# A change to a kernel

A Trainium2 kernel in raw Bass. Each change is traced through the code before it is run; then its result is given, and at the end why.

## The inputs

From the reference program:

~~~python
D_MODEL = 1024
BATCH = 1
SEQ = 256
DEPTH = 2
GRID_W = 64
CTX_LEN = 256
EPS = 1e-6
NEG_INF = -1e30
NA_HEADS = 8
NA_HEAD_DIM = 64
NA_WIDTH = NA_HEADS * NA_HEAD_DIM
NA_KH = 8
NA_KW = 16
SGU_GROUPS = 8
SGU_WIDTH = D_MODEL - NA_WIDTH
SGU_GROUP_DIM = SGU_WIDTH // SGU_GROUPS
SGU_CHUNK = 128
HYB_IN = 3 * NA_WIDTH + 2 * SGU_WIDTH
RET_HEADS = 8
RET_QK_DIM = D_MODEL // RET_HEADS
RET_V_DIM = 2 * RET_QK_DIM
RET_QK_WIDTH = RET_HEADS * RET_QK_DIM
RET_V_WIDTH = RET_HEADS * RET_V_DIM
RET_CHUNK = 128
RET_IN = 2 * RET_QK_WIDTH + 2 * RET_V_WIDTH
ROPE_BASE = 10000.0
D_FF = 2816
CONV_W = 3
N_EVEN = (DEPTH + 1) // 2
N_ODD = DEPTH // 2
N_META = 16
A_HEADS = 4
A_WIDTH = D_MODEL
A_HEAD_DIM = A_WIDTH // A_HEADS
A_CHUNK = 64
B_WIDTH = D_MODEL
B_BLOCKS = 8
B_BLOCK_DIM = B_WIDTH // B_BLOCKS
B_CONV = 4
LRU_C = 8.0
C_HEADS = D_MODEL // 128
C_QK_DIM = D_MODEL // (2 * C_HEADS)
C_V_DIM = 2 * C_QK_DIM
ROT_DIM = C_QK_DIM // 4
ROPE_THETA = 500000.0
Q_BLOCK = 128
def setup_inputs(seed=0):
    out = dict(first_inputs(seed))
    for name, value in second_inputs(seed + 1).items():
        if name != "x":
            out[name + "_2"] = value
    return out
def setup_inputs(seed=0):
    import zlib
    import numpy as np
    out = dict(_drawn_inputs(seed))
    spreads = {}
    factors = {'na_rpb': 21.572,
     'ffn_conv_b': 3.295,
     'lru_conv_b_2': 3.748,
     'lru_b_r_2': 64.0,
     'lru_b_i_2': 63.764,
     'c_lambda_2': 8.0,
     'c_subln_2': 3.688}
    for name, (base, spread) in spreads.items():
        noise = np.random.default_rng([zlib.crc32(name.encode()), seed]).standard_normal(out[name].shape)
        drawn = base * np.exp(spread * noise) if base else spread * noise
        out[name] = __import__('jax').numpy.asarray(drawn.astype(out[name].dtype))
    for name, factor in factors.items():
        out[name] = (out[name] * factor).astype(out[name].dtype)
    return out
~~~

## The kernel

This version passes the check below. Parts that the changes do not touch are left out, as marked.

~~~python
from contextlib import ExitStack
import math
import numpy as np
import concourse.bass as bass
from concourse import mybir
F32 = mybir.dt.float32
F32R = mybir.dt.float32r
ALU = mybir.AluOpType
ACT = mybir.ActivationFunctionType
AX = mybir.AxisListType
P = 128
D = 1024
DC = D // P
SEQ = 256
CTX = 256
META = 16
T1 = CTX + SEQ
# ... lines 18 to 29 left out
    at, n = {}, 0
# ... lines 31 to 36 left out
        at[name] = n
# ... lines 38 to 74 left out
    half, before = {"act": 0, "dve": 0}, None
    for p in projections:
        p.slot0, p.tile0, p.freed0 = slot, tile, freed[p.freed_by]
        owner += [(p.freed_by, p.freed0 + s + 1) for s in range(p.n)]
        p.bank_of = [owner[slot + s - 2] if slot + s >= 2 else None for s in range(min(2, p.n))]
        p.solo_of, p.halves = [], []
        before = before if p.solo else None
        for s in range(p.n if p.solo else 0):
            p.solo_of.append(before or owner[(slot + s - 1) // 2 * 2])
            half[p.freed_by] += 1
            p.halves.append(half[p.freed_by])
            before = (p.freed_by, half[p.freed_by], freed[p.freed_by] + s + 1)
        slot, tile = slot + p.n, tile + p.n * p.tiles
        freed[p.freed_by] += p.n
        p.last = False
        p.next = None
        p.peel = p.freed0 < 2 or p.name in ("ffn0_in0", "mlp0_in0")
    for p, q in zip(projections, projections[1:]):
        p.next = q
    return {p.name: p for p in projections}
class Step:
    def __init__(self, p, i, b):
        self.p, self.i, self.b = p, i, b
        self.s = b if i is None else 2 * i + b
    def parity(self, ahead=0):
        return (self.p.slot0 + self.b + ahead) % 2
    def turn(self, ahead=0):
        n = (self.p.slot0 + self.b + ahead) // 2
        return n if self.i is None else self.i + n
    def tile(self, c):
        return self.p.tile0 + self.s * self.p.tiles + c + 1
def each_slot(eng, p, body, peel=False, after=None):
    if after:
        for s in range(p.n):
            body(Step(p, None, s))
            after(s)
        return
    first = min(2, p.n) if p.peel or peel else 0
    pairs = (p.n - 1 - first) // 2
    if pairs < 2:
        pairs = 0
    for s in range(first):
        body(Step(p, None, s))
    if pairs:
        with eng.Fori(0, pairs) as i:
            for b in range(2):
                body(Step(p, i, first + b))
    for s in range(first + 2 * pairs, p.n):
        body(Step(p, None, s))
def stack_kernel(nc, t, out, layers):
    proj = _number(layers)
    ctx = ExitStack()
    with ctx:
        base = 16512
        def at(name, shape, offset, dt=F32):
            assert offset + 4 * int(np.prod(shape[1:])) <= 229344 - base, name
            return nc.alloc_sbuf_tensor_at(name, shape, dt, offset=base + offset)
        KB = 1024
        w_raw = at("w_raw", [P, 2, SLOT], 0)
        w_hi = at("w_hi", [P, 2, SLOT], 16 * KB, F32R)
        w_lo = at("w_lo", [P, 2, SLOT], 32 * KB, F32R)
        X = at("X", [P, DC, T1], 48 * KB)
        HB = 4352 * 4
        h0 = 64 * KB
        c0 = h0 + 2 * HB
        at_const = [c0]
        def const(name, shape):
            t = at(name, shape, at_const[0])
            at_const[0] += (4 * int(np.prod(shape[1:])) + 31) // 32 * 32
            return t
        vec = const("vec", [P, NVEC])
        ident = const("ident", [P, P])
        ones = const("ones", [P, P])
        swap_ret = const("swap_ret", [P, P])
        swap_c = const("swap_c", [P, P])
        head_sel = const("head_sel", [P, 4, P])
        one_row = const("one_row", [P, T2])
        rope_ret = const("rope_ret", [P, 2, SEQ])
        cvec = at("cvec", [P, DC, 62], at_const[0])
        rope_c = const("rope_c", [P, 2, T2])
        dist = const("dist", [P, SEQ])
# ... lines 156 to 165 stand in the diff
        sq_acc = at("sq_acc", [P, T1], nt0 + 12 * KB)
        sq = at("sq", [P, 2, T1], nt0 + 2 * KB)
        root = at("root", [P, T1], nt0 + 6 * KB)
        rstd = at("rstd", [P, T1], nt0 + 8 * KB)
        nt = at("nt", [P, 2, T1], nt0 + 10 * KB)
        n32 = at("n32", [P, 2, T1], nt0 + 14 * KB)
# ... lines 172 to 178 stand in the diff
        rstd2 = at("rstd2", [P, T2], A + 92 * KB)
        sq4 = at("sq4", [P, 2, T2], A + 53 * KB)
        root4 = at("root4", [P, T2], A + 58 * KB)
        last = at("last", [P, DC, SEQ], h0)
        F_hi = {T1: at("Fhi512", [P, FFH, T1], A + 16 * KB, F32R), SEQ: at("Fhi256", [P, FFH, SEQ], A + 16 * KB, F32R),
                T2: at("Fhi272", [P, MLH, T2], A + 16 * KB, F32R)}
        F_lo = {T1: at("Flo512", [P, FFH, T1], A + 38 * KB, F32R), SEQ: at("Flo256", [P, FFH, SEQ], A + 38 * KB, F32R),
                T2: at("Flo272", [P, MLH, T2], A + 38 * KB, F32R)}
        cgu = at("cgu", [P, 2, 2, T1], A + 60 * KB)
        sg = at("sg", [P, 2, T1], A + 68 * KB)
        hid = at("hid", [P, 2, T1], A + 72 * KB)
        hid2 = at("hid2", [P, 2, 2, T2], A + 72 * KB)
        g_sb = at("g_sb", [P, 4, T1], A + 16 * KB)
        u_sb = at("u_sb", [P, 4, T1], A + 52 * KB)
        v_sb = at("v_sb", [P, 4, 512], A)
        k_sb = at("k_sb", [P, 4, T1], A + 24 * KB)
        q_sb = at("q_sb", [P, 4, T1], A + 32 * KB)
        rpb = at("rpb", [P, 8, 6, GRID_W], A + 40 * KB)
        sgu_w = at("sgu_w", [P, 8, P], A + 52 * KB)
        sgu_b = at("sgu_b", [P, 4, P], A + 56 * KB)
        gT = at("gT", [P, 4, 512], A + 62 * KB)
        sgu_x = at("sgu_x", [P, 512], A + 70 * KB)
        s_sb = at("s_sb", [P, 2, 2, T1], A + 8 * KB)
        pT = at("pT", [P, 2, 2, 4, SEQ], A + 60 * KB)
        SG_hi, SG_lo = at("SGhi", [P, 4, T1], A + 16 * KB, F32R), at("SGlo", [P, 4, T1], A + 52 * KB, F32R)
        AT_hi, AT_lo = at("AThi", [P, 4, T1], A + 32 * KB, F32R), at("ATlo", [P, 4, T1], A + 24 * KB, F32R)
        rk = at("rk", [P, 8, T1], A)
        ro = at("ro", [P, 8, 2, SEQ], A)
        rv = at("rv", [P, 4, 2048], A + 16 * KB)
        rv_out = at("rv_out", [P, 4, 2048], A + 16 * KB, F32R)
        r_ctx = at("r_ctx", [P, 2, SEQ], A + 88 * KB)
        rq = at("rq", [P, 8, SEQ], A + 48 * KB)
        rg = at("rg", [P, 16, SEQ], A + 56 * KB)
        r_dist = at("r_dist", [P, 2, 2, SEQ], A + 72 * KB)
        r_dec = [at(f"r_dec{i}", [P, 4, SEQ], A + (76 + 4 * i) * KB) for i in range(2)]
        r_rope = at("r_rope", [P, 2, 2, SEQ], A + 80 * KB)
        r_e = at("r_e", [P, 2, SEQ], A + 84 * KB)
        r_rs = at("r_rs", [P, 2, SEQ], A + 86 * KB)
        r_sq = at("r_sq", [P, 2, SEQ], A + 90 * KB)
        qk = at("qk", [P, 16, T2], A)
        AB_hi, AB_lo = at("ABhi", [P, 8, T2], A, F32R), at("ABlo", [P, 8, T2], A + 8 * 4 * T2, F32R)
        vF = at("vF", [P, 8, T2], A + 17 * KB)
        og = at("og", [P, 8, T2], A + 26 * KB)
        xb = at("xb", [P, 8, T2], A + 35 * KB)
        gate = at("gate", [P, 8, T2], A + 44 * KB)
        vT = at("vT", [P, 3, D], A + 53 * KB)
        l_t1 = at("l_t1", [P, 2, T2], A + 78 * KB - 256)
        IF = at("IF", [P, 12, T2], A + 65 * KB)
        c_mask = at("c_mask", [P, 2, T2], A + 80 * KB)
        lru_w = at("lru_w", [P, 2, 8, P], A + 84 * KB)
        m0, m1 = h0 + 8 * 4 * T2, h0 + HB + 8 * 4 * T2
        m_Dk = at("m_Dk", [P, 3, T2], m0)
        m_P = at("m_P", [P, 3, T2], m0 + 12 * T2)
        m_E = at("m_E", [P, T2], m0 + 24 * T2)
        m_ad = at("m_ad", [P, T2], m0 + 28 * T2)
        m_h = at("m_h", [P, 2, T2], m1)
        m_sqr = at("m_sqr", [P, 2, T2], m1 + 8 * T2)
        m_rt = at("m_rt", [P, 2, T2], m1 + 16 * T2)
        l_e2 = at("l_e2", [P, 2, T2], m1 + 24 * T2)
        cq = at("cq", [P, 8, T2], A)
        ck = at("ck", [P, 8, T2], A + 9 * KB)
        cvF = at("cvF", [P, 8, T2], A + 18 * KB)
        cvT = at("cvT", [P, 3, D], A + 27 * KB)
        c_sb = at("c_sb", [P, 3, 2, T2], A + 39 * KB)
        cP = at("cP", [P, 2, 3, SEQ], A + 46 * KB)
        c_rope = at("c_rope", [P, 2, 2, T2], A + 53 * KB)
        co = at("co", [P, 4, SEQ], A + 58 * KB)
        csq = at("csq", [P, 2, SEQ], A + 62 * KB)
        crt = at("crt", [P, 4, SEQ], A + 64 * KB)
        c_table = at("c_table", [P, 2, T2], A + 69 * KB)
        wk = ctx.enter_context(nc.psum_tensor("wk", [P, 4, 512], F32))
        acc = ctx.enter_context(nc.psum_tensor("acc", [P, 4, 512], F32))
        sems = {}
        def sem(name):
            sems[name] = ctx.enter_context(nc.semaphore(name))
            return sems[name]
        w_loaded = [sem("w_loaded0"), sem("w_loaded1")]
        hi_done, lo_done = sem("w_hi_done"), sem("w_lo_done")
        acc_ready = sem("acc_ready")
        freed = {"act": sem("acc_freed_act"), "dve": sem("acc_freed_dve")}
# ... lines 259 to 438 left out
        def act_ada_pair(act, i):
# ... lines 440 to 442 left out
            act.activation(ada_rows[0][:, i % 2, :], wk[:, 1 + i % 2, 0:256], ACT.Copy).then_inc(ada_staged, 1)
        def act_ada(act, first, last):
            for s in range(first, last):
                n, a, b, _ = ada_group(s - ADA_FIRST)
                act.wait_ge(ada_used, s + 1)
                if s - ADA_FIRST == b - 1:
                    if n >= 1:
                        act.wait_ge(ada_done, ADA_PAIRS + n)
                    act.activation(ada_rows[1][:, 0, :], wk[:, 2, 0:256], ACT.Copy).then_inc(ada_staged, 1)
# ... lines 452 to 454 left out
        def pe_ada_first(pe):
            pe.wait_ge(s_cvec, 1)
            for i in range(ADA_PAIRS):
# ... lines 458 to 465 left out
                for c in range(2):
                    o = wk[:, 3, 0:32].rearrange("p (j x) -> p j x", j=2)[:, :, 4 * i + 2 * c:4 * i + 2 * c + 2]
                    mm = pe.matmul(o, ada_rows[0][:, i % 2, c * P:(c + 1) * P],
# ... lines 469 to 478 left out
        def pe_ada_close(pe, g):
# ... lines 480 to 483 left out
            for c in range(2):
                o = wk[:, 3, x:x + 4 * w].rearrange("p (j x) -> p j x", x=4)[:, :, 2 * c:2 * c + 2]
                mm = pe.matmul(o, ada_rows[1][:, 0, c * P:(c + 1) * P], V("pad", 0, 2 * w).rearrange("p (j s) -> p j s", s=2),
# ... lines 487 to 502 left out
        def dve_plain(dve, name, after=None):
# ... lines 504 to 586 left out
        def act_norm(act, j, meanwhile=None, between=None):
# ... lines 588 to 602 left out
            for c in range(DC):
# ... lines 604 to 611 left out
                act.activation(H_hi[n][:, c, 0:n], n32[:, c % 2, 0:n], ACT.Copy).then_inc(hhi_ready, 1)
        def dve_norm(dve, j, meanwhile=None):
# ... lines 614 to 619 left out
            def lo(c):
                dve.wait_ge(hhi_ready, DC * j + c + 1)
                dve.tensor_tensor(H_lo[n][:, c, 0:n], n32[:, c % 2, 0:n], H_hi[n][:, c, 0:n].bitcast(F32),
# ... lines 623 to 631 left out
        def act_scaled(act, j, c):
# ... lines 633 to 643 left out
            act.activation(H_hi[T2][:, c, 0:n], x, ACT.Identity, scale=NORMS[j][3](0, c)).then_inc(hhi_ready, 1)
        def dve_scaled(dve, j, c):
            n = WIDTH[j]
            dve.wait_ge(hhi_ready, DC * j + c + 1)
            dve.scalar_tensor_tensor(H_lo[T2][:, c, 0:n], X[:, c, T1 - n:T1], NORMS[j][3](0, c),
                                     H_hi[T2][:, c, 0:n].bitcast(F32), ALU.mult, ALU.subtract).then_inc(h_ready, 1)
# ... lines 650 to 694 left out
        def act_first_norm(act):
            def hi(i):
# ... lines 697 to 704 left out
                for c in (2 * i, 2 * i + 1):
                    act.wait_ge(n32_ctx, c + 1)
                    act.wait_ge(n32_ready, c + 1)
                    act.activation(H_hi[T1][:, c, :], n32[:, c % 2, :], ACT.Copy).then_inc(hhi_ready, 1)
# ... lines 709 to 725 left out
        def dve_first_norm(dve):
# ... lines 727 to 741 left out
            for i in range(4):
# ... lines 743 to 755 left out
                for c in (2 * i, 2 * i + 1):
                    dve.wait_ge(hhi_ready, c + 1)
                    dve.tensor_tensor(H_lo[T1][:, c, :], n32[:, c % 2, :], H_hi[T1][:, c, :].bitcast(F32),
# ... lines 759 to 849 left out
        def act_ffn_in(act, layer, half, after=None):
# ... lines 851 to 965 left out
        def pe_ffn(pe, layer, half, j, after_in=None, after_out=None):
            n = proj[ffn_name(layer, half, "in")].T
            f0 = (2 * layer + half) * FFH
            project(pe, ffn_name(layer, half, "in"), lambda k: H_hi[n][:, k, :], lambda k: H_lo[n][:, k, :],
# ... lines 970 to 1003 left out
        def dve_copy_tokens(dve, name, dst, after=None):
# ... lines 1005 to 1578 left out
        def dve_add(dve, name, after=None, meanwhile={}, scaled=None):
# ... lines 1580 to 1615 left out
        def pe_mlp(pe, layer, j):
            for half in range(2):
                g0 = (2 * layer + half) * MLH
                n = (T2, SEQ)[layer]
                project(pe, f"mlp{layer}_in{half}", lambda k: H_hi[T2][:, k, 0:n], lambda k: H_lo[T2][:, k, 0:n],
# ... lines 1621 to 1945 left out
        def act_lru(act):
# ... lines 1947 to 1952 left out
            for i in range(4):
                act.wait_ge(l_h, 3 * i + 3)
                act.activation(H_hi[T2][:, 8 + 2 * i:10 + 2 * i, :], XC[:, 2 * i:2 * i + 2, :], ACT.Copy).then_inc(l_hi, 1)
# ... lines 1956 to 1982 left out
        def dve_lru(dve, link):
# ... lines 1984 to 1993 left out
            def low(i):
                dve.wait_ge(l_hi, i + 1)
                dve.tensor_tensor(H_lo[T2][:, 8 + 2 * i:10 + 2 * i, :], XC[:, 2 * i:2 * i + 2, :],
                                  H_hi[T2][:, 8 + 2 * i:10 + 2 * i, :].bitcast(F32), ALU.subtract).then_inc(l_lo, 1)
# ... lines 1998 to 2112 left out
        def pe_c_stage(pe, x_hi, x_lo):
            for s in range(C_OUT):
                project(pe, C_SLOTS[s], x_hi, x_lo, need=h_need(pe, 6) if s == 0 else None, fill=lambda _, j, s=s: pe_c(pe, s, j, 16))
            project(pe, "c_outa", lambda k: H_hi[T2][:, 8 + k, 0:SEQ], lambda k: H_lo[T2][:, 8 + k, 0:SEQ],
# ... lines 2117 to 2119 left out
            project(pe, "c_outb", lambda k: H_hi[T2][:, 12 + k, 0:SEQ], lambda k: H_lo[T2][:, 12 + k, 0:SEQ],
# ... lines 2121 to 2164 left out
        def act_c_hi(act, h):
            act.wait_ge(c_fin, 2 * h + 2)
            act.activation(H_hi[T2][:, 8 + h, 0:SEQ], co[:, h % 4, :], ACT.Copy).then_inc(c_hi, 1)
# ... lines 2168 to 2280 left out
        def dve_c_lo(dve, h):
            dve.wait_ge(c_hi, h + 1)
            dve.tensor_tensor(H_lo[T2][:, 8 + h, 0:SEQ], co[:, h % 4, :], H_hi[T2][:, 8 + h, 0:SEQ].bitcast(F32),
# ... lines 2284 to 2529 left out
        def _(pe):
            pe_first_norm(pe)
            pe_ada_first(pe)
            hyb = (lambda k: H_hi[T1][:, k, :], lambda k: H_lo[T1][:, k, :])
# ... lines 2534 to 2558 left out
            ret = (lambda k: H_hi[T1][:, k, LAT:T1], lambda k: H_lo[T1][:, k, LAT:T1])
# ... lines 2560 to 2572 left out
            second = (lambda k: H_hi[T2][:, k, :], lambda k: H_lo[T2][:, k, :])
# ... lines 2574 to 2583 left out
            project(pe, "ab_out1", lambda k: H_hi[T2][:, 8 + k, :], lambda k: H_lo[T2][:, 8 + k, :],
# ... lines 2585 to 2692 left out
    at = np.arange(8)[None, None, :, None, None] * 465 + rows * 31 + cols
# ... lines 2694 to 2706 left out
~~~

## The check

Each version is built for the chip and then run in the instruction-level simulator with its race detector on. The run must end, and the outputs must be finite and agree with the reference within bounds. A version can fail by a data race, a semaphore race, a deadlock, NaN or inf, wrong values, a read of memory that it has not written, or a refusal by the build. The simulator fills memory that was never written with NaN and refuses most reads of bytes that still belong to an earlier tile.

## Change 1, to the kernel above

~~~diff
--- before.py
+++ after.py
@@ -156,10 +156,10 @@
         mod = const("mod", [P, 2, 48, 2])
         gains = const("gains", [P, 2, 4, 2, DC])
         tiny = const("tiny", [P, 96])
-        A = at_const[0]
-        H_hi = {T1: at("Hhi512", [P, DC, T1], h0, F32R), SEQ: at("Hhi256", [P, 16, SEQ], h0, F32R),
+        A = (at_const[0] + 127) // 128 * 128 + 64
+        H_hi = {T1: at("Hhi512", [P, DC, T1], h0 + 64, F32R), SEQ: at("Hhi256", [P, 16, SEQ], h0 + 64, F32R),
                 T2: at("Hhi272", [P, 16, T2], h0, F32R)}
-        H_lo = {T1: at("Hlo512", [P, DC, T1], h0 + HB, F32R), SEQ: at("Hlo256", [P, 16, SEQ], h0 + HB, F32R),
+        H_lo = {T1: at("Hlo512", [P, DC, T1], h0 + HB + 64, F32R), SEQ: at("Hlo256", [P, 16, SEQ], h0 + HB + 64, F32R),
                 T2: at("Hlo272", [P, 16, T2], h0 + HB, F32R)}
         Y = at("Y", [P, DC, T1], A)
         nt0 = A + 60 * KB - 256
@@ -172,7 +172,7 @@
         ada_first = [at(f"ada_first{i}", [P, SLOT], o) for i, o in enumerate(
             (nt0 + 18 * KB, A + 50 * KB, A, A + 8 * KB, A + 16 * KB, A + 24 * KB, A + 34 * KB, A + 42 * KB))]
         ada_ring = at("ada_ring", [P, 2, SLOT], nt0 + 18 * KB)
-        ada_rows = [at("ada_rows0", [P, 2, 256], A + 32 * KB), at("ada_rows1", [P, 1, 256], h0 + 16 * KB)]
+        ada_rows = [at("ada_rows0", [P, 2, 256], A + 32 * KB), at("ada_rows1", [P, 1, 256], h0 + 16 * KB + 64)]
         sq2 = at("sq2", [P, 2, T2], A + 85 * KB)
         sq2_acc = at("sq2_acc", [P, T2], A + 88 * KB)
         root2 = at("root2", [P, T2], A + 90 * KB)
~~~

### Trace

1. The diff, in order.
 - `A` goes from `at_const[0]` to `(at_const[0] + 127) // 128 * 128 + 64`, so every buffer addressed through `A` or `nt0` shifts.
 - `Hhi512` and `Hhi256` move to `h0 + 64`; `Hhi272` stays at `h0`.
 - `Hlo512` and `Hlo256` move to `h0 + HB + 64`; `Hlo272` stays at `h0 + HB`.
 - `ada_rows1` moves from `h0 + 16 * KB` to `h0 + 16 * KB + 64`.
 - No semaphore, loop, shape, dtype or PSUM bank changes.

2. The H area. `HB = 4352 * 4` = 17408. Relative to `h0`, `Hhi512` is 8 * 512 * 4 = 16384 bytes and covers 64..16448. `Hhi256` is 16 * 256 * 4 = 16384, the same range. `Hlo512` covers 17472..33856, below 2 * HB = 34816, where `c0` and `vec` begin. `X` ends at 48 KB + 16 KB = `h0`. No constant or residual byte is taken.

3. Does `ada_rows1` hit a live T1 operand? It is 1024 bytes at 16448..17472. `Hhi512` ends at exactly 16448 and `Hlo512` begins at exactly 17472. Without the shift of `ada_rows1`, its first 64 bytes would lie under chunk 7 of `Hhi512`; with it both edges meet without overlap.

4. Bytes 17408..17472 of `ada_rows1` are now also the first 16 floats of chunk 0 of `Hlo272`, a new alias. Its writer is `dve_scaled` at T2. Previously `ada_rows1` lay under chunk 15 of `Hhi272` (16320..17408) and under `m_ad`. In the PE block the calls are printed in the order `pe_ada_first`, `hyb`, `ret`, `second`. The place of the last `pe_ada_close` is in omitted lines, and so is the wait before the first T2 norm. In the printed lines the ada rows are produced alongside the first stack, which supports their being dead by T2 but does not fully prove it.

5. Can the different bases of T1 and T2 views break a read? Printed producers and consumers use the same key: `H_hi[T1][:, c, :]` is written by `act_first_norm` and read through `hyb`, while `act_scaled` writes `H_hi[T2]` and `second` reads `H_hi[T2]`. `pe_ffn` picks `H_hi[n]` with n = 512 or 256, both moved. `pe_mlp` always uses `H_hi[T2]`, even with n = 256. No printed read takes bytes through an alias whose base stayed behind.

6. T1 to T2 reuse: chunk 0 of `Hhi272` covers 0..1088, which meets chunk 0 of the moved `Hhi256` (64..1088). Chunk 7 of `Hhi272` ends at 8704; `Hhi256` chunk 7 ends at 8256. `m0` starts at 8704 and used to meet `Hhi512` as well. The widths already made chunk boundaries differ; the exact waits are omitted. `last` at `h0` meets only T2 operands late in the kernel, and both of those are unmoved.

7. Region A. Relative distances remain, including `nt0 = A + 60 * KB - 256`. The constants end no later than `at_const[0]`; `cvec` is 8 * 62 * 4 = 1984 bytes from before `rope_c`, inside its 2176, so it does not touch A. The new A is never below the old one.

8. Space. The limit is 229344 - 16512 = 212832. The deepest end is `ada_ring`: 96000 bytes past A (60 KB - 256 + 18 KB + 16 KB, with SLOT = 2048 from the spacing of `w_raw` and `w_hi`). `rstd2` ends at 95296 and `lru_w` at 94208. A may therefore reach 116832. The constants other than `vec` sum to 12096, so A is 100352 + 12096 + vec = 112448 + vec. `NVEC` is in omitted lines. The shift is 64, 96, 128 or 160 bytes. The greatest new A that fits, congruent to 64 modulo 128, is 116800, so only an old A of 116768, 116800 or 116832 would be refused. The `- 256` in `nt0` hints at a tight total, yet that window is narrow.

9. Alignment. The moved addresses are multiples of 32, hence of 4. The Trainium skill's SBUF page asks that an operand start at a multiple of its element size, which F32 and F32R meet. Engines and memories are the same.

10. Weighing. The riskiest new access is DVE writing `Hlo272` chunk 0 over the last 64 bytes of `ada_rows1`, supported by the stage order in step 4. The T1 edges close exactly by step 3. The remaining doubt is the space assertion of step 8, which would be met at build, first of all. No printed line shows a fault, so a pass is forecast.

Verdict before the run: it passes the check (chance of passing: 77 in 100).

### Result

The version passed the check. It also gave the right result on a Trainium2 chip.

## Why change 1 passed

A near version read memory that it had not written, or went out of bounds:

~~~text
RuntimeError: Attempt to read data for sbuf tensor Hhi512_67 (id: 24) accessed memory that's potentially conflicting with
  - ada_rows1_90 (line 131, 
~~~

From that version to this one:

~~~diff
--- before.py
+++ after.py
@@ -173,5 +173,5 @@
             (nt0 + 18 * KB, A + 50 * KB, A, A + 8 * KB, A + 16 * KB, A + 24 * KB, A + 34 * KB, A + 42 * KB))]
         ada_ring = at("ada_ring", [P, 2, SLOT], nt0 + 18 * KB)
-        ada_rows = [at("ada_rows0", [P, 2, 256], A + 32 * KB), at("ada_rows1", [P, 1, 256], h0 + 16 * KB)]
+        ada_rows = [at("ada_rows0", [P, 2, 256], A + 32 * KB), at("ada_rows1", [P, 1, 256], h0 + 16 * KB + 64)]
         sq2 = at("sq2", [P, 2, T2], A + 85 * KB)
         sq2_acc = at("sq2_acc", [P, T2], A + 88 * KB)
~~~

The change moves `Hhi512` to `h0 + 64`. It holds 8 * 512 * 4 = 16384 bytes, so it now ends at h0 + 16448. `Hlo512` starts at h0 + 17408 + 64 = h0 + 17472. The gap between them is 1024 bytes, exactly the size of `ada_rows1` (`[P, 1, 256]` in F32). `at("ada_rows1", [P, 1, 256], h0 + 16 * KB + 64)` fills that gap from 16448 to 17472 and touches neither neighbour.

The near version left `ada_rows1` at `h0 + 16 * KB`, 16384 to 17408. Its first 64 bytes then lay under the last 16 columns of chunk 7 of `Hhi512`, which `dve_first_norm` and the matmuls of `hyb` both read; `act_ada` writes `ada_rows1` with an ACT copy. The printed part of the message does not say which read was refused, but it names that pair of tensors: a read of `Hhi512_67` in memory "potentially conflicting with" `ada_rows1_90`. The only line that differs between the two versions is the one that moves `ada_rows1`.

The rule comes from the code's byte ranges and from the checker's message: most reads of bytes that another tensor has since taken are refused. The new 64-byte overlap with `Hlo272` drew no report. The space assertion held. The chip run gave the right result.

The trace in hindsight. The forecast was right. Step 3 decided it: it found the exact edges 16448 and 17472, and it named the 64-byte overlap under chunk 7 of `Hhi512` that the near version then hit. The ranges, sizes and the space window recount as written; Steps 4 and 6 rested on left-out lines for the last `pe_ada_close` and for the waits before the T2 stage; step 8 rested on an unprinted `NVEC`. The run settles the space doubt, since the build went through. It also shows that the checker met no conflict at the `Hlo272` alias, though the ordering wait itself remains unprinted.

To carry over. When a hand-placed buffer is shifted by a few bytes, recompute the end of it and the start of every neighbour packed against it, including small scratch tensors placed by their own literal offset, and move clear of it, for instance by the same amount, those that would overlap it while both are live.
